# Two-layer modulated transformer with retention, neighbourhood attention and gated feed-forward

A Trainium2 kernel in raw Bass, and a series of changes to it. Each change is traced through the code, then its result is given.

Each of the five engines runs one hand-written instruction stream, and semaphores order them; `Tally`, `Units` and `Slabs` turn loop registers and Python counts into wait thresholds that grow with the layer index `l`. Most weights arrive as slabs in `raw`, ACT and DVE split them into high and low parts `wh` and `wl`, and PE forms each product from three matmuls, scores into `sc` and most others into two alternating PSUM units. A layer runs modulation, four retention heads, the gated retention output into `merged`, four pairs of neighbourhood-attention heads, the output projection and a gated feed-forward. The GpSimd stream `g` loads constants, states, context and bias strips, and stores `st`, `nkst` and `nvst`, while `x` is parked in `x_keep` because `yret` takes its bytes. Scratch tiles from offset `Z` upward are reused from phase to phase, so a store has to be waited for before its bytes get a new owner.

## The inputs

The reference program's inputs, by name, type and shape:

~~~text
x_prompt: float32 [1, 128, 1024]
x_sample: float32 [1, 512, 1024]
cache_na_k: float32 [1, 2, 128, 8, 64]
cache_na_v: float32 [1, 2, 128, 8, 64]
state_ret: float32 [1, 2, 2, 4, 128, 256]
c: float32 [1, 1024]
c_ctx: float32 [1024]
w_ada: float32 [2, 1024, 6144]
b_ada: float32 [2, 6144]
norm_pre_mix: float32 [2, 1024]
norm_post_mix: float32 [2, 1024]
norm_pre_ffn: float32 [2, 1024]
norm_post_ffn: float32 [2, 1024]
w_in: float32 [2, 1024, 4608]
ret_decay_logit: float32 [2, 2, 4]
ret_gn_gain: float32 [2, 1024]
na_rpb: float32 [2, 8, 15, 31]
w_ret_out: float32 [2, 1024, 1024]
w_na_out: float32 [2, 512, 1024]
w_gate: float32 [2, 1024, 2048]
w_o: float32 [2, 1024, 1024]
w_ffn_gate: float32 [2, 1024, 2816]
w_ffn_up: float32 [2, 1024, 2816]
w_ffn_down: float32 [2, 2816, 1024]
~~~

## The kernel

This version passes the check below. Parts that the changes do not touch are left out, as marked.

~~~python
from contextlib import ExitStack, contextmanager
import numpy as np
import concourse.bass as bass
from concourse import mybir
P = 128
D = 1024
KD = D // P
NS, NP_ = 512, 128
T = NS + NP_
HALF = T // 2
DEPTH = 2
RH, DV = 4, 256
NPAIR = 4
GW, GR = 64, 8
WIN = 16
DFF = 2816
FB = DFF // 256
SLAB = 2048
ADA = 6 * D // 256
MAIN = 58
NPAR = 5 * KD + 6 * KD
EPS = 1e-6
K_SCALE = P ** -0.5
Q_SCALE = 64 ** -0.5
BIG = 1e30
F32 = mybir.dt.float32
F32R = mybir.dt.float32r
F16 = mybir.dt.float16
BF16 = mybir.dt.bfloat16
ACT = mybir.ActivationFunctionType
ALU = mybir.AluOpType
N_PRE_MIX, N_POST_MIX, N_PRE_FFN, N_POST_FFN, GN, B_ADA = (KD * i for i in range(6))
SH1, SC1, G1, SH2, SC2, G2 = (KD * i for i in range(6))
BLOCKS = [(0, 2, 0), (0, 3, 1), (1, 3, 1), (2, 2, 2)]
KIND_W = [256, 384, 256]
KIND_AT = [0, 384, 896]
STRIP_AT = [128, 0, 0]
MASK_AT = [0, 256, 640]
BIASW = 1280
DIAG, CTX_DIAG = 384, 896
RELW = 2 * NS
class Tally:
    def __init__(self, step=1):
        self.step, self.count, self.loops = step, 0, []
    def add(self, n=1):
        self.count += n * self.step
    def value(self, more=0):
        v = self.count + more * self.step
        for i, per in self.loops:
            v = i * per + v
        return v
class Units(Tally):
    def __init__(self, eng, tiles, ready, free):
        super().__init__()
        self.eng, self.tiles, self.ready, self.free = eng, tiles, ready, free
    def uses(self, back=0):
        v = (self.count - back) // 2
        for i, per in self.loops:
            assert per % 2 == 0
            v = i * (per // 2) + v
        return v
    def tile(self, back=0):
        return self.tiles[(self.count - back) % 2]
    def take(self):
        self.eng.wait_ge(self.free[self.count % 2], self.uses())
        return self.tile()
    def give(self, instruction):
        instruction.then_inc(self.ready, 1)
        self.add()
    def get(self):
        self.eng.wait_ge(self.ready, self.value(1))
        return self.tile()
    def release(self, instruction):
        instruction.then_inc(self.free[self.count % 2], 1)
        self.add()
    def wait_all_done(self):
        self.eng.wait_ge(self.ready, self.value())
    def wait_released(self, back):
        self.eng.wait_ge(self.free[(self.count - back) % 2], self.uses(back) + 1)
class Slabs(Tally):
    def slot(self):
        return self.count % 2
    def uses(self):
        v = self.count // 2
        for i, per in self.loops:
            assert per % 2 == 0
            v = i * (per // 2) + v
        return v
@contextmanager
def loop(eng, trips, tallies):
    before = {t: t.count for t in tallies}
    with eng.Fori(0, trips) as i:
        for t, per in tallies.items():
            t.loops.append((i, per * t.step))
        yield i
    for t, per in tallies.items():
        assert t.count - before[t] == per * t.step, (per, (t.count - before[t]) / t.step)
        t.loops.pop()
        t.count = before[t] + trips * per * t.step
def build(nc, x_in, w_main, w_down, w_ada, params, decay, state_in, ctx_k, ctx_v, strips, cvec,
          rope_in, rel_in, pos_in, mask_in, zpos_in, ident_in,
          x_out, k_out, v_out, state_out, x_keep):
    ctx = ExitStack()
    with ctx:
        arena0 = -(-nc.sbuf_base // 32) * 32
        room = nc.sbuf_usable_end - arena0
        nc.alloc_sbuf_tensor("arena", [P, (room - 64) // 4], F32)
        top = [0]
        def at(name, shape, offset, dt=F32):
            return nc.alloc_sbuf_tensor_at(name, shape, dt, offset=arena0 + offset)
        def fixed(name, shape, dt=F32):
            n = int(np.prod(shape[1:])) * (2 if dt in (F16, BF16) else 4)
            t = at(name, shape, top[0], dt)
            top[0] += -(-n // 32) * 32
            return t
        def sem(name):
            return ctx.enter_context(nc.semaphore(name))
        hmh = fixed("hmh", [P, KD, T], F32R)
        hml = fixed("hml", [P, KD, T], F32R)
        raw = [fixed(f"raw{s}", [P, SLAB]) for s in range(2)]
        wh = [fixed(f"wh{s}", [P, SLAB], F32R) for s in range(2)]
        wl = [fixed(f"wl{s}", [P, SLAB], F32R) for s in range(2)]
        rope = fixed("rope", [P, 2, NS])
        rel = fixed("rel", [P, RELW], F16)
        pos = fixed("pos", [P, 2, NS], F16)
        mask = fixed("mask", [P, 896], BF16)
        zpos = fixed("zpos", [P, 2])
        ident = fixed("ident", [P, P])
        ones = fixed("ones", [P, P])
        par_all = fixed("par_all", [P, DEPTH, NPAR])
        decay_all = fixed("decay_all", [P, DEPTH, 2 * RH])
        par = fixed("par", [P, NPAR])
        lg = fixed("lg", [P, 2 * RH])
        lt = fixed("lt", [P, 6, 2 * RH])
        lgh = fixed("lgh", [P, 3])
# ... lines 136 to 144 left out
        epsc = fixed("epsc", [P, 1])
        sums = fixed("sums", [P, 10])
        rsum = fixed("rsum", [P, 10])
        nmax = fixed("nmax", [P, 10])
        Z = top[0]
        class Map:
            def __init__(self, start):
                self.p = Z + start
            def __call__(self, name, shape, dt=F32):
                n = int(np.prod(shape[1:])) * (2 if dt in (F16, BF16) else 4)
                t = at(name, shape, self.p, dt)
                self.p += -(-n // 32) * 32
                assert self.p <= room, (name, self.p, room)
                return t
        B = KD * T * 4
        merged = at("merged", [P, KD, T], Z)
        mix = at("mix", [P, KD, T], Z)
        x = at("x", [P, KD, T], Z + B)
        yret = at("yret", [P, KD, T], Z + B)
# ... lines 164 to 216 left out
        scratch_b.append(Map(2 * B)("ff_b", [P, 2, T]))
        unit = [ctx.enter_context(nc.psum_tensor(f"unit{i}", [P, 2, 512], F32)) for i in range(2)]
        sc = [ctx.enter_context(nc.psum_tensor(f"sc{i}", [P, 512], F32)) for i in range(2)]
        tp = [ctx.enter_context(nc.psum_tensor(f"tp{i}", [P, 512], F32)) for i in range(2)]
        def sems(names):
            return [sem(n) for n in names.split()]
        raw_in, w_hi, w_lo = ([sem(f"{n}{i}") for i in range(2)] for n in ("raw_in", "w_hi", "w_lo"))
        ada_in = [sem(f"ada_in{i}") for i in range(4)]
        unit_ready = sem("unit_ready")
        carried = sem("carried")
        unit_free = [sem(f"unit_free{i}") for i in range(2)]
        unit_hi, const_in, const_set, ada_used, cs_ready, mod_ready = sems("unit_hi const_in const_set ada_used cs_ready mod_ready")
        d_in, d_hi, d_lo = sems("d_in d_hi d_lo")
        sq_ready, sq_used, rstd_ready, xt_ready, f_ready, hm_ready = sems("sq_ready sq_used rstd_ready xt_ready f_ready hm_ready")
        osq_ready, ssq_added, accg_ready, xn_ready, x_saved, x_back = sems("osq_ready ssq_added accg_ready xn_ready x_saved x_back")
        lg_e, lg_z, lgh_ready, dexp_ready, swap_ready, roped, qk_hi, qk_ready = sems("lg_e lg_z lgh_ready dexp_ready swap_ready roped qk_hi qk_ready")
        qd_full, qd_hi, qd_ready, s0_in, s0_hi, s0_ready = sems("qd_full qd_hi qd_ready s0_in s0_hi s0_ready")
        sc_ready, p_full, p_hi, p_ready, kt_ready, kz_hi, kz_ready = sems("sc_ready p_full p_hi p_ready kt_ready kz_hi kz_ready")
        st_psum, st_ready, st_saved, ysq_ready, yret_ready = sems("st_psum st_ready st_saved ysq_ready yret_ready")
        yr_hi, yr_ready, merged_ready, yn_hi, yn_ready, m_hi, m_ready = sems("yr_hi yr_ready merged_ready yn_hi yn_ready m_hi m_ready")
        ck_in, ck_hi, ck_ready, cv_in, cv_hi, cv_ready, strip_in, strip_used = sems("ck_in ck_hi ck_ready cv_in cv_hi cv_ready strip_in strip_used")
        nsc_ready, s_ready, e_ready, t_ready, pt_hi, pt_ready, pt_used = sems("nsc_ready s_ready e_ready t_ready pt_hi pt_ready pt_used")
        nkst_ready, nvst_ready, nk_saved, nv_saved, y_saved = sems("nkst_ready nvst_ready nk_saved nv_saved y_saved")
        hid_hi, hid_ready = sems("hid_hi hid_ready")
        block = ctx.enter_context(nc.Block())
        def f32(ap):
            return ap.bitcast(F32)
        def carry(engine):
            engine.sem_inc(carried, 1)
        def halves(ap):
            return ap.rearrange("p (a b) -> p a b", a=2)
        def flat(ap):
            return ap.rearrange("p a b -> p (a b)")
        def row(ap):
            if len(ap.shape) == 3:
                return ap.rearrange("a p n -> (a p) n")
            return ap.rearrange("a p b n -> (a p) b n")
        STREAMS = ((0, slice(0, NS)), (1, slice(NS, T)))
        @block.sync
        def _(sp):
            split = Tally()
            with loop(sp, DEPTH * MAIN // 2 + 1, {split: 1}) as i:
                for n in range(2):
                    sp.wait_ge(w_lo[n], split.value())
                    sp.dma_start(raw[n][:, :], row(w_main[bass.ds(i * 2 + n, 1), :, :])).then_inc(raw_in[n], 16)
                split.add()
        @block.gpsimd
        def _(g):
            g.memset(ones[:, :], 1.0).then_inc(const_set, 1)
            g.memset(epsc[:, :], EPS).then_inc(const_set, 1)
            g.dma_start(x[:, :, :], x_in).then_inc(x_back, 16)
            for to, of in ((cv[:, :, :], cvec), (par_all[:, :, :], params), (decay_all[:, :, :], decay),
                           (ident[:, :], ident_in), (zpos[:, :], zpos_in), (rope[:, :, :], rope_in),
                           (rel[:, :], rel_in), (pos[:, :, :], pos_in),
                           (mask[:, :], mask_in)):
                g.dma_start(to, of).then_inc(const_in, 16)
            lay, used, heads, pairs, downs = Tally(), Tally(), Tally(), Tally(), Tally()
            with loop(g, DEPTH, {lay: 1, used: ADA, heads: RH, pairs: NPAIR, downs: FB}) as l:
                g.wait_ge(accg_ready, lay.value() * KD)
                carry(g)
                with loop(g, ADA // 4, {used: 4}) as i:
                    for n in range(4):
                        g.wait_ge(ada_used, used.value())
                        carry(g)
                        g.dma_start(ada[n][:, :, :],
                                    w_ada[bass.ds(l * ADA + i * 4 + n, 1), :, :].rearrange("a p (k n) -> (a p) k n", k=KD))\
                         .then_inc(ada_in[n], 16)
                    used.add(4)
                g.wait_ge(hm_ready, lay.value() * 2 * KD + KD)
                carry(g)
                g.dma_start(x_keep, x[:, :, :]).then_inc(x_saved, 16)
                with loop(g, RH, {heads: 1}) as h:
                    g.wait_ge(s0_ready, heads.value())
                    carry(g)
                    g.dma_start(s0r[:, :, :], row(state_in[bass.ds(l * RH + h, 1), :, :, :])).then_inc(s0_in, 16)
                    g.wait_ge(st_ready, heads.value(1))
                    carry(g)
                    g.dma_start(row(state_out[bass.ds(l * RH + h, 1), :, :, :]), st[:, :, :]).then_inc(st_saved, 16)
                    heads.add()
                g.wait_ge(merged_ready, lay.value() * 2 * KD + KD)
                carry(g)
                g.dma_start(cvr[:, :], row(ctx_v[bass.ds(l, 1), :, :])).then_inc(cv_in, 16)
                with loop(g, NPAIR, {pairs: 1}) as p:
                    g.wait_ge(ck_ready, pairs.value())
                    carry(g)
                    g.dma_start(ckr[:, :], row(ctx_k[bass.ds(l * NPAIR + p, 1), :, :])).then_inc(ck_in, 16)
                    g.wait_ge(strip_used, pairs.value())
                    carry(g)
                    g.dma_start(strip[:, :, :], row(strips[bass.ds(l * NPAIR + p, 1), :, :, :])).then_inc(strip_in, 16)
                    g.wait_ge(nkst_ready, pairs.value(1))
                    carry(g)
                    g.dma_start(row(k_out[bass.ds(l * NPAIR + p, 1), :, :]), nkst[:, :]).then_inc(nk_saved, 16)
                    pairs.add()
                g.wait_ge(nvst_ready, lay.value() * 2 + 2)
                carry(g)
                g.dma_start(row(v_out[bass.ds(l, 1), :, :]), nvst[:, :]).then_inc(nv_saved, 16)
                g.wait_ge(merged_ready, lay.value() * 2 * KD + 2 * KD)
                g.wait_ge(x_saved, lay.value() * 16 + 16)
                carry(g)
                g.dma_start(x[:, :, :], x_keep).then_inc(x_back, 16)
                g.wait_ge(ssq_added, lay.value() * 2 * KD + KD)
                carry(g)
                with loop(g, FB, {downs: 1}) as i:
                    g.wait_ge(d_lo, downs.value())
                    carry(g)
                    g.dma_start(draw[:, :, :],
                                w_down[bass.ds(l * FB + i, 1), :, :].rearrange("a p (k n) -> (a p) k n", k=2)).then_inc(d_in, 16)
                    downs.add()
                lay.add()
            g.wait_ge(xn_ready, 2 * DEPTH * KD)
            g.dma_start(x_out, x[:, :, :]).then_inc(y_saved, 16)
            g.wait_ge(st_saved, 16 * DEPTH * RH)
            g.wait_ge(nk_saved, 16 * DEPTH * NPAIR)
            g.wait_ge(nv_saved, 16 * DEPTH)
            g.wait_ge(y_saved, 16)
        @block.tensor
        def _(pe):
            U = Units(pe, unit, unit_ready, unit_free)
            S = Slabs()
            lay, ada_n, heads, pairs, sqs, downs, hids = (Tally() for _ in range(7))
            def product(out, a, b, first, last):
                pe.matmul(out, a[0], b[0], start=first, stop=False)
                pe.matmul(out, a[0], b[1], start=False, stop=False)
                return pe.matmul(out, a[1], b[0], start=False, stop=last)
            def linear(w, acts, chunks, wait_chunk=None):
                u = U.take()
# ... lines 343 to 353 left out
            def slab(cols, chunks, wait=True):
                s_ = S.slot()
                pe.wait_ge(w_lo[s_], S.uses() + 1)
                S.add()
                hi, lo = (t[s_][:, 0:chunks * cols].rearrange("p (k n) -> p k n", k=chunks) for t in (wh, wl))
                return lambda c: (lambda k: (hi[:, k, c * P:(c + 1) * P], lo[:, k, c * P:(c + 1) * P])), hi, lo
            def values():
                _, hi, lo = slab(256, KD)
                for tiles in (range(4), range(4, 5)):
                    u = U.take()
                    for t in tiles:
                        out = u[:, t % 4 // 2, t % 2 * 256:t % 2 * 256 + 256]
                        for k in range(KD):
                            a = [m[:, k, t * P:(t + 1) * P] for m in (hmh, hml)]
                            mm = product(out, a, (hi[:, k, :], lo[:, k, :]), k == 0, k == KD - 1)
                    U.give(mm)
            def stats(sq):
                u = U.take()
                for c in range(KD):
                    pe.wait_ge(sq_ready, sqs.value(c + 1))
                    for h in range(2):
                        mm = pe.matmul(u[:, h, 0:HALF], ones[:, :], sq[:, c % 2, h * HALF:(h + 1) * HALF],
                                       start=c == 0, stop=c == KD - 1)
                    if c < KD - 2:
                        mm.then_inc(sq_used, 1)
                U.give(mm)
                sqs.add(KD)
            def total(ssq, which):
                pe.wait_ge(ssq_added, which)
                u = U.take()
                for h in range(2):
                    mm = pe.matmul(u[:, h, 0:HALF], ones[:, :], ssq[:, h * HALF:(h + 1) * HALF], start=True, stop=True)
                U.give(mm)
            pe.wait_ge(const_set, 2)
            pe.wait_ge(const_in, 16 * 9)
            stats(scratch_b[2])
            pe.wait_ge(cs_ready, 1)
            per_layer = {U: 236, S: MAIN, lay: 1, ada_n: ADA // 4, heads: RH, pairs: NPAIR, sqs: 2 * KD, downs: FB, hids: FB}
            with loop(pe, DEPTH, per_layer) as l:
# ... lines 393 to 402 left out
                def hm_wait(part):
                    return lambda k: pe.wait_ge(hm_ready, lay.value() * 2 * KD + part * KD + k + 1)
                with loop(pe, RH // 2, {U: 20, S: 6, heads: 2}):
                    for hh in range(2):
                        w, _, _ = slab(256, KD)
                        linear(w(0), (hmh, hml), KD, hm_wait(0) if hh == 0 else None)
                        linear(w(1), (hmh, hml), KD)
                        values()
                        pe.wait_ge(qk_ready, heads.value() * 2 + 2)
                        pe.transpose(tp[0][:, 0:P], ks[:, NS:T], ident[:, :]).then_inc(kt_ready, 1)
                        def score(i):
                            if i >= 2:
                                pe.wait_ge(p_full, heads.value() * 5 + i - 1)
                            n = NS if i < 4 else P
                            keys = [t[:, i * P:(i + 1) * P] for t in (kh, kl)]
                            qrs = [t[:, 0:NS] if i < 4 else t[:, NS:T] for t in (qh, ql)]
                            product(sc[i % 2][:, 0:n], keys, qrs, True, True).then_inc(sc_ready, 1)
                        score(0)
# ... lines 421 to 465 left out
                    w, _, _ = slab(256, KD)
                    linear(w(0), (hmh, hml), KD)
                    linear(w(1), (hmh, hml), KD)
                    w, _, _ = slab(256, KD)
                    linear(w(0), (yrh, yrl), KD, lambda k: pe.wait_ge(yr_ready, lay.value() * KD + k + 1))
                    linear(w(1), (yrh, yrl), KD)
                for _ in range(2):
                    values()
                pe.wait_ge(cv_ready, lay.value(1))
                carry(pe)
                with loop(pe, NPAIR // 2, {U: 8, S: 2, pairs: 2}) as pp:
                    for ph_ in range(2):
                        w, _, _ = slab(256, KD)
                        linear(w(0), (hmh, hml), KD)
                        linear(w(1), (hmh, hml), KD)
                        U.wait_released(2)
                        U.wait_released(1)
                        pe.wait_ge(ck_ready, pairs.value(1))
                        ou = None
                        def score(v):
# ... lines 486 to 489 left out
                            if j < 4:
# ... lines 491 to 494 left out
                                mm = product(sc[v % 2][:, n:n + P], q, [t[rows, :] for t in (ckh, ckl)], True, True)
                            else:
                                mm = product(sc[v % 2][:, 0:P], [t[rows, NS:T] for t in (nqh, nql)],
                                             [t[rows, NS:T] for t in (nkh, nkl)], True, True)
                            mm.then_inc(nsc_ready, 1)
                        def turn(v):
                            n = BLOCKS[v % 5][1] + 1 if v % 5 < 4 else 1
                            pe.wait_ge(e_ready, pairs.value() * 10 + v + 1)
                            if v >= 2:
                                pe.wait_ge(pt_ready, pairs.value() * 10 + v - 1)
                            for i in range(n):
                                mm = pe.transpose(tp[v % 2][:, i * P:(i + 1) * P], s[:, v % 2, i * P:(i + 1) * P], ident[:, :])
                            mm.then_inc(t_ready, 1)
                        def weigh(v, u):
                            hh, j = divmod(v, 5)
                            pe.wait_ge(pt_ready, pairs.value() * 10 + v + 1)
                            out = u[:, 0, j * P + hh * 64:j * P + hh * 64 + 64] if j < 4 else u[:, 1, hh * 64:hh * 64 + 64]
                            tiles = [BLOCKS[j][0] + i for i in range(BLOCKS[j][1])] + ["ctx"] if j < 4 else [4]
                            col = pp * 256 + (ph_ * P + hh * 64)
                            for i, t in enumerate(tiles):
                                if t == "ctx":
                                    vals = [m[:, bass.ds(col, 64)] for m in (cvh, cvl)]
                                else:
                                    vals = [m[:, t, bass.ds(col, 64)] for m in (nvh, nvl)]
                                mm = product(out, [m[:, v % 2, i * P:(i + 1) * P] for m in (pth, ptl)], vals,
                                             i == 0, i == len(tiles) - 1)
                            if v < 9:
                                mm.then_inc(pt_used, 1)
                            return mm
                        for v in range(12):
                            if v < 10:
# ... lines 526 to 539 left out
                for J in range(2):
# ... lines 541 to 545 left out
                    for c in range(4):
                        linear(w(c), (ynh, ynl), NPAIR,
                               (lambda k: pe.wait_ge(yn_ready, lay.value() * NPAIR + k + 1)) if J == 0 and c == 0 else None)
                with loop(pe, 2, {U: 4, S: 2}):
                    for n in range(2):
                        w, _, _ = slab(256, KD)
                        linear(w(0), (mh, ml), KD, (lambda k: pe.wait_ge(m_ready, lay.value() * KD + k + 1)) if n == 0 else None)
                        linear(w(1), (mh, ml), KD)
                total(scratch_a[0], lay.value() * 2 * KD + KD)
                stats(scratch_a[2])
                def gate_up(first=False):
                    for n in range(2):
                        w, _, _ = slab(256, KD)
                        linear(w(0), (hmh, hml), KD, hm_wait(1) if first and n == 0 else None)
                        linear(w(1), (hmh, hml), KD)
                def down(buf):
                    pe.wait_ge(d_lo, downs.value(1))
                    pe.wait_ge(hid_ready, downs.value(1) * 2)
                    for c in range(KD):
                        linear(lambda k: (dwh[:, k, c * P:(c + 1) * P], dwl[:, k, c * P:(c + 1) * P]),
                               (hidh[:, buf, :, :], hidl[:, buf, :, :]), 2)
                    downs.add()
# ... lines 568 to 579 left out
        def _(act):
            U = Units(act, unit, unit_ready, unit_free)
            S = Slabs()
            lay, heads, pairs, sqs, hms, downs, hids, osq = (Tally() for _ in range(8))
            def split():
                U.wait_all_done()
                n = S.slot()
                act.wait_ge(raw_in[n], (S.uses() + 1) * 16)
                act.activation(wh[n][:, :], raw[n][:, :], ACT.Copy).then_inc(w_hi[n], 1)
                S.add()
            def hi_of_unit(out, view, scale=1.0):
                act.activation(out, view, ACT.Copy, scale=scale).then_inc(unit_hi, 1)
            def squares(sq):
                for c in range(KD):
                    if c >= 2:
                        act.wait_ge(sq_used, sqs.value() * 6 + c - 1)
                    yield c
                    act.activation(sq[:, c % 2, :], x[:, c, :], ACT.Square).then_inc(sq_ready, 1)
                sqs.add()
            def root(rstd):
                u = U.get()
                U.release(act.activation(halves(rstd[:, :]), u[:, :, 0:HALF], ACT.Sqrt, bias=epsc[:, 0:1], scale=1.0 / D))
            def modulated(t, f, scale, shift_at):
# ... lines 603 to 613 left out
                hms.add(KD)
            act.wait_ge(const_set, 2)
            act.wait_ge(x_back, 16)
            for c in squares(scratch_b[2]):
                pass
            act.wait_ge(const_in, 16 * 9)
            act.activation(cs[:, :, :], cv[:, :, :], ACT.Silu).then_inc(cs_ready, 1)
            for n in range(2):
# ... lines 622 to 625 left out
            with loop(act, DEPTH, per_layer) as l:
# ... lines 627 to 631 left out
                with loop(act, RH // 2, {U: 20, S: 6, heads: 2}):
                    for hh in range(2):
# ... lines 634 to 669 left out
                        def p_split(i):
                            act.wait_ge(p_full, heads.value() * 5 + i + 1)
                            n = NS if i < 4 else P
                            act.activation(ph[:, i * NS:i * NS + n], pst[:, i % 2, 0:n], ACT.Copy).then_inc(p_hi, 1)
                        def gate_c(c):
                            u = U.get()
                            U.release(act.activation(halves(sg[:, c, :]), u[:, :, 0:HALF], ACT.Silu))
# ... lines 677 to 688 left out
                        act.wait_ge(st_psum, heads.value(1))
                        act.wait_ge(st_saved, heads.value() * 16)
                        act.activation(st[:, :, :], tp[1][:, :].rearrange("p (d n) -> p d n", d=2), ACT.Copy).then_inc(st_ready, 1)
                        U.add()
# ... lines 693 to 707 left out
                for n in range(2):
# ... lines 709 to 713 left out
                    if n == 0:
                        act.wait_ge(nv_saved, lay.value() * 16)
                    act.activation(nvst[:, cols], u[:, 0, 0:256], ACT.Copy).then_inc(nvst_ready, 1)
                    hi_of_unit(nvh[:, 4, cols], u[:, 0, 0:256])
# ... lines 718 to 721 left out
                with loop(act, NPAIR // 2, {U: 8, S: 2, pairs: 2}) as pp:
                    for ph_ in range(2):
                        for to, scale in ((nqh, -Q_SCALE), (nkh, 1.0)):
                            u = U.get()
                            if scale == 1.0:
                                act.wait_ge(nk_saved, pairs.value() * 16)
                                act.activation(nkst[:, :], u[:, 1, 192:HALF], ACT.Copy).then_inc(nkst_ready, 1)
                            hi_of_unit(halves(to[:, :]), u[:, :, 0:HALF], scale)
# ... lines 730 to 733 left out
                        def width(v):
                            return (BLOCKS[v % 5][1] + 1) * P if v % 5 < 4 else P
                        for v in range(11):
                            if v < 10:
# ... lines 738 to 755 left out
                    act.activation(ynh[:, c, :], yna[:, c, :], ACT.Copy).then_inc(yn_hi, 1)
                for J in range(2):
                    for n in range(2):
                        for c in range(2):
                            u = U.get()
                            U.release(act.activation(halves(gate4[:, 2 * n + c, :]), u[:, :, 0:HALF], ACT.Sigmoid))
                        split()
                    U.add(4)
                    split()
                act.wait_ge(nk_saved, pairs.value() * 16)
                act.wait_ge(nv_saved, lay.value(1) * 16)
                for c in range(KD):
                    act.wait_ge(merged_ready, lay.value() * 2 * KD + KD + c + 1)
                    act.activation(mh[:, c, :], merged[:, c, :], ACT.Copy).then_inc(m_hi, 1)
                act.wait_ge(m_ready, lay.value() * KD + KD)
                with loop(act, 2, {U: 4, S: 2, osq: 4}) as i:
                    for n in range(4):
                        u = U.get()
                        if n >= 2:
                            act.wait_ge(ssq_added, osq.value(n - 1))
# ... lines 776 to 791 left out
                def gate_up(buf):
                    for n in range(2):
                        u = U.get()
                        U.release(act.activation(halves(sig[:, :]), u[:, :, 0:HALF], ACT.Silu))
                        U.add()
                        U.wait_released(1)
                        act.activation(hidh[:, buf, n, :], hid[:, :], ACT.Copy).then_inc(hid_hi, 1)
                        split()
                def down_split():
                    U.wait_all_done()
                    act.wait_ge(d_in, downs.value(1) * 16)
                    act.activation(dwh[:, :, :], draw[:, :, :], ACT.Copy).then_inc(d_hi, 1)
                    downs.add()
# ... lines 805 to 828 left out
        def _(dve):
            U = Units(dve, unit, unit_ready, unit_free)
            S = Slabs()
            lay, heads, pairs, hms, downs, hids, osq, his = (Tally() for _ in range(8))
            def split():
                n = S.slot()
                dve.wait_ge(w_hi[n], S.uses() + 1)
                dve.tensor_tensor(wl[n][:, :], raw[n][:, :], f32(wh[n][:, :]), ALU.subtract).then_inc(w_lo[n], 1)
                S.add()
            def lo(out, full, hi):
                return dve.tensor_tensor(out, full, f32(hi), ALU.subtract)
            def wait_hi():
                his.add()
                dve.wait_ge(unit_hi, his.value())
            def inverse_root(rstd):
                U.add()
                U.wait_released(1)
                dve.reciprocal(rstd[:, :], rstd[:, :])
                dve.drain()
            def modulate(t, f, rstd):
                for c in range(KD + 1):
                    if c < KD:
                        if c >= 2:
                            dve.wait_ge(f_ready, hms.value(c - 1))
                        dve.tensor_tensor(t[:, c % 2, :], x[:, c, :], rstd[:, :], ALU.mult).then_inc(xt_ready, 1)
                    if c >= 1:
                        dve.wait_ge(f_ready, hms.value(c))
                        lo(hml[:, c - 1, :], f[:, (c - 1) % 2, :], hmh[:, c - 1, :]).then_inc(hm_ready, 1)
                hms.add(KD)
            def residual(rstd, ready):
                for c in range(0, KD, 2):
                    for n in range(2):
                        dve.tensor_tensor(mix[:, c + n, :], mix[:, c + n, :], rstd[:, :], ALU.mult)
                    dve.drain()
                    for n in range(2):
                        dve.tensor_tensor(x[:, c + n, :], x[:, c + n, :], mix[:, c + n, :], ALU.add).then_inc(xn_ready, 1)
            def sum_squares(sq, ssq, n):
                for c in range(n):
                    dve.drain()
                    dve.wait_ge(osq_ready, osq.value(c + 1))
                    dve.tensor_tensor(ssq[:, :], ssq[:, :], sq[:, c % 2, :], ALU.add).then_inc(ssq_added, 1)
                osq.add(n)
            def layer_constants(l):
# ... lines 872 to 906 left out
                a.then_inc(mod_ready, 1)
            dve.wait_ge(const_in, 16 * 9)
            split()
            split()
            per_layer = {U: 236, S: MAIN, lay: 1, heads: RH, pairs: NPAIR, hms: 2 * KD, downs: FB, hids: 2 * FB,
                         osq: 2 * KD, his: 2 * RH + 4 + 2 * NPAIR}
            with loop(dve, DEPTH, per_layer) as l:
# ... lines 914 to 916 left out
                with loop(dve, RH // 2, {U: 20, S: 6, heads: 2, his: 4}) as hp:
                    for hh in range(2):
# ... lines 919 to 959 left out
                        def decay_(i):
                            dve.wait_ge(sc_ready, heads.value() * 5 + i + 1)
                            n, at_ = (NS, DIAG - P * i) if i < 4 else (P, CTX_DIAG)
                            dve.tensor_tensor(pst[:, i % 2, 0:n], sc[i % 2][:, 0:n], dst[:, at_:at_ + n], ALU.mult)\
                               .then_inc(p_full, 1)
                        def p_lo(i):
                            n = NS if i < 4 else P
                            dve.wait_ge(p_hi, heads.value() * 5 + i + 1)
                            lo(pl[:, i * NS:i * NS + n], pst[:, i % 2, 0:n], ph[:, i * NS:i * NS + n]).then_inc(p_ready, 1)
# ... lines 969 to 991 left out
                        dve.drain()
                        if hh == 0:
                            dve.wait_ge(x_saved, lay.value(1) * 16)
                        for c in range(2):
                            a = dve.scalar_tensor_tensor(out=flat(yret[:, bass.ds(head * 2 + c, 1), :]), in0=y[:, c, :],
                                                         scalar=gainh[:, c:c + 1], in1=sg[:, c, :], op0=ALU.mult, op1=ALU.mult)
                        a.then_inc(yret_ready, 1)
                        heads.add()
                dve.drain()
                dve.wait_ge(st_saved, heads.value() * 16)
                for c in range(KD):
                    dve.wait_ge(yr_hi, lay.value() * KD + c + 1)
                    lo(yrl[:, c, :], yret[:, c, :], yrh[:, c, :]).then_inc(yr_ready, 1)
                with loop(dve, KD // 2, {U: 4, S: 2}) as j:
                    U.add(2)
                    split()
                    for c in range(2):
                        u = U.get()
                        U.wait_released(2)
# ... lines 1011 to 1031 left out
                with loop(dve, NPAIR // 2, {U: 8, S: 2, pairs: 2, his: 4}):
                    for _ in range(2):
# ... lines 1034 to 1041 left out
                        for v in range(11):
                            if v in (0, 5):
# ... lines 1044 to 1046 left out
                                for kind in range(3):
                                    n = KIND_W[kind]
                                    a = dve.tensor_tensor(bias[:, KIND_AT[kind]:KIND_AT[kind] + n],
                                                          mask[:, MASK_AT[kind]:MASK_AT[kind] + n],
                                                          strip[:, v // 5, STRIP_AT[kind]:STRIP_AT[kind] + n], ALU.subtract)
                                if v == 5:
                                    a.then_inc(strip_used, 1)
                                dve.drain()
                            if v < 10:
                                j = v % 5
                                if j < 4:
                                    at_, n = KIND_AT[BLOCKS[j][2]], KIND_W[BLOCKS[j][2]] + P
                                else:
                                    at_, n = KIND_W[0], P
                                dve.wait_ge(nsc_ready, pairs.value() * 10 + v + 1)
                                if v >= 2:
                                    dve.wait_ge(t_ready, pairs.value() * 10 + v - 1)
                                carry(dve)
                                dve.tensor_tensor_reduce(s[:, v % 2, 0:n], sc[v % 2][:, 0:n], bias[:, at_:at_ + n], 1.0, 3e38,
                                                         ALU.add, ALU.min, nmax[:, v:v + 1]).then_inc(s_ready, 1)
                            if v >= 1:
                                j = (v - 1) % 5
                                n = KIND_W[BLOCKS[j][2]] + P if j < 4 else P
                                dve.wait_ge(pt_hi, pairs.value() * 10 + v)
                                lo(ptl[:, (v - 1) % 2, 0:n], tp[(v - 1) % 2][:, 0:n], pth[:, (v - 1) % 2, 0:n]).then_inc(pt_ready, 1)
                        dve.reciprocal(rsum[:, :], sums[:, :])
                        dve.drain()
# ... lines 1074 to 1090 left out
                    for c in range(4):
                        dve.drain()
                        u = U.get()
                        U.wait_released(4)
                        U.release(dve.tensor_tensor(halves(mtmp[:, :]), u[:, :, 0:HALF], halves(gate4[:, c, :]), ALU.mult))
                        dve.drain()
                        dve.tensor_tensor(merged[:, J * 4 + c, :], merged[:, J * 4 + c, :], mtmp[:, :], ALU.add)\
                           .then_inc(merged_ready, 1)
                    split()
                dve.wait_ge(nk_saved, pairs.value() * 16)
                dve.wait_ge(nv_saved, lay.value(1) * 16)
                for c in range(KD):
                    dve.wait_ge(m_hi, lay.value() * KD + c + 1)
                    lo(ml[:, c, :], merged[:, c, :], mh[:, c, :]).then_inc(m_ready, 1)
                dve.memset(scratch_a[0][:, :], 0.0)
                with loop(dve, 2, {U: 4, S: 2, osq: 4}):
                    for n in range(2):
                        U.add(2)
                        sum_squares(scratch_a[2], scratch_a[0], 2)
                        split()
# ... lines 1111 to 1115 left out
                def gate_up(buf):
                    for n in range(2):
                        U.add()
                        dve.drain()
                        u = U.get()
                        U.wait_released(1)
                        U.release(dve.tensor_tensor(halves(hid[:, :]), u[:, :, 0:HALF], halves(sig[:, :]), ALU.mult))
                        hids.add()
                        dve.wait_ge(hid_hi, hids.value())
                        lo(hidl[:, buf, n, :], hid[:, :], hidh[:, buf, n, :]).then_inc(hid_ready, 1)
                        split()
                def down_split():
                    downs.add()
                    dve.wait_ge(d_hi, downs.value())
                    lo(dwl[:, :, :], draw[:, :, :], dwh[:, :, :]).then_inc(d_lo, 1)
                def down(first=False):
                    dve.drain()
                    for c in range(KD):
                        u = U.get()
                        if first is True:
                            a = dve.tensor_copy(halves(mix[:, c, :]), u[:, :, 0:HALF])
                        else:
                            a = dve.tensor_tensor(halves(mix[:, c, :]), u[:, :, 0:HALF], halves(mix[:, c, :]), ALU.add)
                        U.release(a)
# ... lines 1140 to 1155 left out
def slabs_of(w, cols):
    K, N = w.shape
    return w.reshape(K // P, P, N // cols, cols).transpose(2, 1, 0, 3).reshape(N // cols, P, K // P * cols)
def feature_major(v):
    return np.swapaxes(v.reshape(*v.shape[:-1], KD, P), -1, -2)
def main_slabs(w_in, w_gate, w_ret_out, w_na_out, w_o, w_fg, w_fu):
    q, k, v, g, nq, nk, nv = np.split(w_in, np.cumsum([512, 512, 1024, 1024, 512, 512]), axis=1)
# ... lines 1163 to 1177 left out
    for i in range(DFF // P):
        c = slice(i * P, (i + 1) * P)
        parts.append(slabs_of(np.concatenate([w_fg[:, c], w_fu[:, c]], 1), 256))
    return np.concatenate(parts, 0)
def window_strips(rpb):
    c, r, u, rk = np.ogrid[0:16, 0:GR, 0:48, 0:GR]
    dc, dr = np.broadcast_arrays(u - 16 - c + 15, rk - r + 7)
    ok = (dc >= 0) & (dc < 31)
    padded = np.pad(rpb, ((0, 0), (0, 0), (0, 0), (0, 1)))
    return padded[:, :, dr, np.where(ok, dc, 31)].reshape(rpb.shape[0] * NPAIR, 2, P, 384).transpose(0, 2, 1, 3)
def constants():
    import ml_dtypes
# ... lines 1190 to 1209 left out
def kernel(**inputs):
# ... lines 1211 to 1234 left out
    for name in list(arrays):
        arrays[name] = np.ascontiguousarray(arrays[name])
        args.append(nc.dram_tensor(name, arrays[name].shape, mybir.dt.from_np(arrays[name].dtype), kind="ExternalInput").ap())
    args += [nc.dram_tensor(name, shape, F32, kind="ExternalOutput").ap() for name, shape in outs.items()]
    args.append(nc.dram_tensor("x_keep", (P, KD, T), F32, kind="Internal").ap())
# ... lines 1240 to 1248 left out
~~~

## The check

Each version is built for the chip and then run in the instruction-level simulator with its race detector on. The run must end, and the outputs must be finite and agree with the reference within bounds. A version can fail by a data race (a PSUM bank conflict among them), a semaphore race, a deadlock, NaN or inf, wrong values, a read of memory that it has not written, or a refusal by the build. The simulator fills memory that was never written with NaN and refuses most reads of bytes that still belong to an earlier tile.

## Change 1, to the kernel above

~~~diff
--- before.py
+++ after.py
@@ -223,7 +223,6 @@
         raw_in, w_hi, w_lo = ([sem(f"{n}{i}") for i in range(2)] for n in ("raw_in", "w_hi", "w_lo"))
         ada_in = [sem(f"ada_in{i}") for i in range(4)]
         unit_ready = sem("unit_ready")
-        carried = sem("carried")
         unit_free = [sem(f"unit_free{i}") for i in range(2)]
         unit_hi, const_in, const_set, ada_used, cs_ready, mod_ready = sems("unit_hi const_in const_set ada_used cs_ready mod_ready")
         d_in, d_hi, d_lo = sems("d_in d_hi d_lo")
@@ -241,8 +240,8 @@
         block = ctx.enter_context(nc.Block())
         def f32(ap):
             return ap.bitcast(F32)
-        def carry(engine):
-            engine.sem_inc(carried, 1)
+        def carry(register):
+            return register + 1
         def halves(ap):
             return ap.rearrange("p (a b) -> p a b", a=2)
         def flat(ap):
@@ -273,52 +272,52 @@
             lay, used, heads, pairs, downs = Tally(), Tally(), Tally(), Tally(), Tally()
             with loop(g, DEPTH, {lay: 1, used: ADA, heads: RH, pairs: NPAIR, downs: FB}) as l:
                 g.wait_ge(accg_ready, lay.value() * KD)
-                carry(g)
+                carry(l)
                 with loop(g, ADA // 4, {used: 4}) as i:
                     for n in range(4):
                         g.wait_ge(ada_used, used.value())
-                        carry(g)
+                        carry(l)
                         g.dma_start(ada[n][:, :, :],
                                     w_ada[bass.ds(l * ADA + i * 4 + n, 1), :, :].rearrange("a p (k n) -> (a p) k n", k=KD))\
                          .then_inc(ada_in[n], 16)
                     used.add(4)
                 g.wait_ge(hm_ready, lay.value() * 2 * KD + KD)
-                carry(g)
+                carry(l)
                 g.dma_start(x_keep, x[:, :, :]).then_inc(x_saved, 16)
                 with loop(g, RH, {heads: 1}) as h:
                     g.wait_ge(s0_ready, heads.value())
-                    carry(g)
+                    carry(l)
                     g.dma_start(s0r[:, :, :], row(state_in[bass.ds(l * RH + h, 1), :, :, :])).then_inc(s0_in, 16)
                     g.wait_ge(st_ready, heads.value(1))
-                    carry(g)
+                    carry(l)
                     g.dma_start(row(state_out[bass.ds(l * RH + h, 1), :, :, :]), st[:, :, :]).then_inc(st_saved, 16)
                     heads.add()
                 g.wait_ge(merged_ready, lay.value() * 2 * KD + KD)
-                carry(g)
+                carry(l)
                 g.dma_start(cvr[:, :], row(ctx_v[bass.ds(l, 1), :, :])).then_inc(cv_in, 16)
                 with loop(g, NPAIR, {pairs: 1}) as p:
                     g.wait_ge(ck_ready, pairs.value())
-                    carry(g)
+                    carry(l)
                     g.dma_start(ckr[:, :], row(ctx_k[bass.ds(l * NPAIR + p, 1), :, :])).then_inc(ck_in, 16)
                     g.wait_ge(strip_used, pairs.value())
-                    carry(g)
+                    carry(l)
                     g.dma_start(strip[:, :, :], row(strips[bass.ds(l * NPAIR + p, 1), :, :, :])).then_inc(strip_in, 16)
                     g.wait_ge(nkst_ready, pairs.value(1))
-                    carry(g)
+                    carry(l)
                     g.dma_start(row(k_out[bass.ds(l * NPAIR + p, 1), :, :]), nkst[:, :]).then_inc(nk_saved, 16)
                     pairs.add()
                 g.wait_ge(nvst_ready, lay.value() * 2 + 2)
-                carry(g)
+                carry(l)
                 g.dma_start(row(v_out[bass.ds(l, 1), :, :]), nvst[:, :]).then_inc(nv_saved, 16)
                 g.wait_ge(merged_ready, lay.value() * 2 * KD + 2 * KD)
                 g.wait_ge(x_saved, lay.value() * 16 + 16)
-                carry(g)
+                carry(l)
                 g.dma_start(x[:, :, :], x_keep).then_inc(x_back, 16)
                 g.wait_ge(ssq_added, lay.value() * 2 * KD + KD)
-                carry(g)
+                carry(l)
                 with loop(g, FB, {downs: 1}) as i:
                     g.wait_ge(d_lo, downs.value())
-                    carry(g)
+                    carry(l)
                     g.dma_start(draw[:, :, :],
                                 w_down[bass.ds(l * FB + i, 1), :, :].rearrange("a p (k n) -> (a p) k n", k=2)).then_inc(d_in, 16)
                     downs.add()
@@ -472,7 +471,7 @@
                 for _ in range(2):
                     values()
                 pe.wait_ge(cv_ready, lay.value(1))
-                carry(pe)
+                carry(l)
                 with loop(pe, NPAIR // 2, {U: 8, S: 2, pairs: 2}) as pp:
                     for ph_ in range(2):
                         w, _, _ = slab(256, KD)
@@ -762,8 +761,6 @@
                         split()
                     U.add(4)
                     split()
-                act.wait_ge(nk_saved, pairs.value() * 16)
-                act.wait_ge(nv_saved, lay.value(1) * 16)
                 for c in range(KD):
                     act.wait_ge(merged_ready, lay.value() * 2 * KD + KD + c + 1)
                     act.activation(mh[:, c, :], merged[:, c, :], ACT.Copy).then_inc(m_hi, 1)
@@ -998,7 +995,6 @@
                         a.then_inc(yret_ready, 1)
                         heads.add()
                 dve.drain()
-                dve.wait_ge(st_saved, heads.value() * 16)
                 for c in range(KD):
                     dve.wait_ge(yr_hi, lay.value() * KD + c + 1)
                     lo(yrl[:, c, :], yret[:, c, :], yrh[:, c, :]).then_inc(yr_ready, 1)
@@ -1061,7 +1057,7 @@
                                 dve.wait_ge(nsc_ready, pairs.value() * 10 + v + 1)
                                 if v >= 2:
                                     dve.wait_ge(t_ready, pairs.value() * 10 + v - 1)
-                                carry(dve)
+                                carry(l)
                                 dve.tensor_tensor_reduce(s[:, v % 2, 0:n], sc[v % 2][:, 0:n], bias[:, at_:at_ + n], 1.0, 3e38,
                                                          ALU.add, ALU.min, nmax[:, v:v + 1]).then_inc(s_ready, 1)
                             if v >= 1:
@@ -1097,8 +1093,6 @@
                         dve.tensor_tensor(merged[:, J * 4 + c, :], merged[:, J * 4 + c, :], mtmp[:, :], ALU.add)\
                            .then_inc(merged_ready, 1)
                     split()
-                dve.wait_ge(nk_saved, pairs.value() * 16)
-                dve.wait_ge(nv_saved, lay.value(1) * 16)
                 for c in range(KD):
                     dve.wait_ge(m_hi, lay.value() * KD + c + 1)
                     lo(ml[:, c, :], merged[:, c, :], mh[:, c, :]).then_inc(m_ready, 1)
~~~

The change drops the `carried` semaphore, makes `carry` return `register + 1` without issuing an instruction, and removes `act` and `dve` waits on `st_saved`, `nk_saved` and `nv_saved`. Two things are to be checked: whether writes of `mh`, `ml` and `yrl` stay clear of bytes the DMAs still read from `nkst`, `nvst` and `st`, and whether each wait before a former `carry` still gates the instruction after it.

ACT fills `st` and waits for earlier stores only: `act.wait_ge(st_saved, heads.value() * 16)` asks for 0, 16, 32 and 48 over the heads of layer 0. The fourth store takes `st_saved` to 64, and the removed `dve.wait_ge(st_saved, heads.value() * 16)` asked for exactly 64. No printed DVE line writes `st`, so that wait must have served bytes which `st` shares with a later DVE output. The removed `nk_saved` and `nv_saved` waits stood in the same way before the writes of `mh` and `ml`; losing them would be a second fault, met later, because those writes follow all of attention.

`carry(l)` builds an expression and issues nothing. Each wait still stands ahead of its instruction in the same queue, so the gating holds.

After `yrl`, DVE enters `loop(dve, KD // 2, {U: 4, S: 2})`, which makes the first eight writes of `merged`, placed at `Z`, the start of the reused scratch, and so the likely new owner of `st`'s bytes. `U.get()` orders them after PE's products of `yrh` and `yrl`, and that chain reaches `st_saved` only at 48. DVE therefore writes `merged` with the fourth head's read of `st` unordered, a data race.

Verdict: it fails with a data race.

Result: the version failed with a data race.

~~~text
RaceCondition: Single-core race (core 0)
WRITE(merged_83) without proper synchronization with prior op READ(st_92) that updates st_saved to 64, but this WRITE only waited on st_saved >= 48. The prior op is SDMA packets on SWDGE queue 0 (qPoolDynamic) engines 0,1,2,3,4,5,6,7,8,9,10,11,12,13,14,15 (#42 on engine 0).
Prior Instruction I-286 :  PL DMACopy wait:S[st_ready]>=R[Pool_tmp_283] out=[dt.float32@state_out_set:R[Pool_tmp_278][[512, 128], [1, 512]], R64[Pool_bcreg1_lo:Pool_bcreg1_hi]] in=[dt.float32@st_92_set:[[512, 128], [1, 512]], R64[Pool_bcreg1_lo:Pool_bcreg1_hi]] queue=qPoolDynamic mode=Copy oob_is_err=True cce_op=AluOpType.bypass single_packet=False ant_dge_precooked=False  update:S[st_saved]+=16
[cut]
~~~

## Change 2, to the kernel above

~~~diff
--- before.py
+++ after.py
@@ -109,7 +109,7 @@
         def at(name, shape, offset, dt=F32):
             return nc.alloc_sbuf_tensor_at(name, shape, dt, offset=arena0 + offset)
         def fixed(name, shape, dt=F32):
-            n = int(np.prod(shape[1:])) * (2 if dt in (F16, BF16) else 4)
+            n = int(np.prod(shape[1:])) * (2 if dt in (F16,) else 4)
             t = at(name, shape, top[0], dt)
             top[0] += -(-n // 32) * 32
             return t
@@ -123,7 +123,7 @@
         rope = fixed("rope", [P, 2, NS])
         rel = fixed("rel", [P, RELW], F16)
         pos = fixed("pos", [P, 2, NS], F16)
-        mask = fixed("mask", [P, 896], BF16)
+        mask = fixed("mask", [P, 896], F16)
         zpos = fixed("zpos", [P, 2])
         ident = fixed("ident", [P, P])
         ones = fixed("ones", [P, P])
@@ -151,7 +151,7 @@
             def __init__(self, start):
                 self.p = Z + start
             def __call__(self, name, shape, dt=F32):
-                n = int(np.prod(shape[1:])) * (2 if dt in (F16, BF16) else 4)
+                n = int(np.prod(shape[1:])) * (2 if dt in (F16,) else 4)
                 t = at(name, shape, self.p, dt)
                 self.p += -(-n // 32) * 32
                 assert self.p <= room, (name, self.p, room)
@@ -241,6 +241,10 @@
         block = ctx.enter_context(nc.Block())
         def f32(ap):
             return ap.bitcast(F32)
+        def wait_constants(engine):
+            engine.wait_ge(const_in, 16 * 6)
+            for s_ in (st_saved, nk_saved, nv_saved):
+                engine.wait_ge(s_, 16)
         def carry(engine):
             engine.sem_inc(carried, 1)
         def halves(ap):
~~~

The change declares `mask` as `F16` instead of `BF16`, counts only `F16` as two bytes in `fixed` and `Map`, and defines a helper `wait_constants`. Two things are to be checked: whether the values of `mask_in` reach `mask` in a form from which `bias` is computed correctly, and whether every tile still sized by `fixed` and `Map` gets enough bytes and stays within `room`.

`mask` is filled by `g.dma_start(to, of)` from `mask_in`, whose dtype follows the host array through `mybir.dt.from_np`. `constants` has `import ml_dtypes`, which numpy needs for bfloat16 and not for float16, so the source stays bfloat16 while the tile is now float16. The Trainium skill's page "DMA: Bandwidth & Descriptors" gives casting during a transfer to the GpSimd queue, and `g` is that queue, so the values are converted.

A mask entry that excludes a key must outweigh every score, and the named constant that can serve for it is `BIG = 1e30`. bfloat16 has the exponent range of float32 and holds it. float16 ends at 65504, so the conversion yields infinity. DVE's first read, for kind 0, takes `mask` columns 0 to 255 to form `bias`, and the excluded entries there are infinite.

`mask` takes 896 × 2 = 1792 bytes under either dtype, counting `BF16` as four bytes can only enlarge a tile, and no other printed tile has that dtype. `wait_constants` is never called. The sizes hold, but the tile holds inf, which the check does not accept.

Verdict: it produces NaN or inf.

Result: the version produced NaN or inf.

~~~text
NonfiniteError: mask_60 has 16384 nonfinite elements, 50%
~~~

## Change 3, to the kernel above

This one passes the check and is taken as given; later changes start from it.

~~~diff
--- before.py
+++ after.py
@@ -298,17 +298,17 @@
                 g.dma_start(cvr[:, :], row(ctx_v[bass.ds(l, 1), :, :])).then_inc(cv_in, 16)
                 with loop(g, NPAIR, {pairs: 1}) as p:
                     g.wait_ge(ck_ready, pairs.value())
-                    carry(g)
+                    g.wait_ge(const_set, 2)
                     g.dma_start(ckr[:, :], row(ctx_k[bass.ds(l * NPAIR + p, 1), :, :])).then_inc(ck_in, 16)
                     g.wait_ge(strip_used, pairs.value())
-                    carry(g)
+                    g.wait_ge(const_set, 2)
                     g.dma_start(strip[:, :, :], row(strips[bass.ds(l * NPAIR + p, 1), :, :, :])).then_inc(strip_in, 16)
                     g.wait_ge(nkst_ready, pairs.value(1))
-                    carry(g)
+                    g.wait_ge(const_set, 2)
                     g.dma_start(row(k_out[bass.ds(l * NPAIR + p, 1), :, :]), nkst[:, :]).then_inc(nk_saved, 16)
                     pairs.add()
                 g.wait_ge(nvst_ready, lay.value() * 2 + 2)
-                carry(g)
+                g.wait_ge(const_set, 2)
                 g.dma_start(row(v_out[bass.ds(l, 1), :, :]), nvst[:, :]).then_inc(nv_saved, 16)
                 g.wait_ge(merged_ready, lay.value() * 2 * KD + 2 * KD)
                 g.wait_ge(x_saved, lay.value() * 16 + 16)
~~~

## Change 4, on top of change 3

~~~diff
--- before.py
+++ after.py
@@ -287,28 +287,21 @@
                 g.dma_start(x_keep, x[:, :, :]).then_inc(x_saved, 16)
                 with loop(g, RH, {heads: 1}) as h:
                     g.wait_ge(s0_ready, heads.value())
-                    carry(g)
                     g.dma_start(s0r[:, :, :], row(state_in[bass.ds(l * RH + h, 1), :, :, :])).then_inc(s0_in, 16)
                     g.wait_ge(st_ready, heads.value(1))
-                    carry(g)
                     g.dma_start(row(state_out[bass.ds(l * RH + h, 1), :, :, :]), st[:, :, :]).then_inc(st_saved, 16)
                     heads.add()
                 g.wait_ge(merged_ready, lay.value() * 2 * KD + KD)
-                carry(g)
                 g.dma_start(cvr[:, :], row(ctx_v[bass.ds(l, 1), :, :])).then_inc(cv_in, 16)
                 with loop(g, NPAIR, {pairs: 1}) as p:
                     g.wait_ge(ck_ready, pairs.value())
-                    g.wait_ge(const_set, 2)
                     g.dma_start(ckr[:, :], row(ctx_k[bass.ds(l * NPAIR + p, 1), :, :])).then_inc(ck_in, 16)
                     g.wait_ge(strip_used, pairs.value())
-                    g.wait_ge(const_set, 2)
                     g.dma_start(strip[:, :, :], row(strips[bass.ds(l * NPAIR + p, 1), :, :, :])).then_inc(strip_in, 16)
                     g.wait_ge(nkst_ready, pairs.value(1))
-                    g.wait_ge(const_set, 2)
                     g.dma_start(row(k_out[bass.ds(l * NPAIR + p, 1), :, :]), nkst[:, :]).then_inc(nk_saved, 16)
                     pairs.add()
                 g.wait_ge(nvst_ready, lay.value() * 2 + 2)
-                g.wait_ge(const_set, 2)
                 g.dma_start(row(v_out[bass.ds(l, 1), :, :]), nvst[:, :]).then_inc(nv_saved, 16)
                 g.wait_ge(merged_ready, lay.value() * 2 * KD + 2 * KD)
                 g.wait_ge(x_saved, lay.value() * 16 + 16)
~~~

The change deletes the `carry(g)` calls around the `s0r`, `st` and `cvr` DMAs and the `const_set` waits around the `ckr`, `strip`, `nkst` and `nvst` DMAs. Two things are to be checked: whether each remaining wait by itself holds back the register-addressed DMA directly after it, and whether no engine relies on the count of `carried` or on the removed `const_set` waits.

The waits left in front of the DMAs ask for `l * 4 + h` on `s0_ready`, `l * 4 + h + 1` on `st_ready`, `l * 16 + 8` on `merged_ready`, `l * 4 + p` on `ck_ready` and `strip_used`, `l * 4 + p + 1` on `nkst_ready`, and `l * 2 + 2` on `nvst_ready`. Each now stands directly before its DMA. The Trainium skill's page "DMA: Bandwidth & Descriptors" states that a semaphore wait happens on the issuing sequencer before dispatch. The wait alone is therefore the gate, and registers such as `l * RH + h` do not change between it and the DMA. In the other direction, ACT still waits on `st_saved` and `nk_saved` before it refills `st` and `nkst`, and the DMAs still give those counts.

`carried` is only incremented in the printed lines; none of them waits on it, so its lower total holds nothing back. `const_set` reports the memsets of `ones` and `epsc`. None of the DMAs that lost this wait touches either tile, and PE and ACT each keep their own `wait_ge(const_set, 2)` ahead of their work.

Verdict: it passes the check.

Result: the version passed the check.
